# A change to a kernel

A Trainium2 kernel in Tile for eight cores. Each change is traced through the code before it is run; then its result is given, and at the end why.

## The inputs

From the reference program:

~~~python
D_MODEL = 1024
BATCH = 1
SEQ = 512
DEPTH = 1
D_MIX = D_MODEL
D_SSM = D_MIX // 2
SSM_GROUP = 16
N_SSM_GROUPS = D_SSM // SSM_GROUP
SSM_STATE = 64
D_ATTN = D_MIX - D_SSM
HEAD_DIM = 64
N_HEADS = D_ATTN // HEAD_DIM
N_KV_HEADS = 2
KV_REP = N_HEADS // N_KV_HEADS
D_KV = N_KV_HEADS * HEAD_DIM
D_IN = D_SSM + D_ATTN + 2 * D_KV
WINDOW = 128
BLOCK = WINDOW
ROPE_THETA = 500000.0
ROPE_DIM = HEAD_DIM // 4
D_FF = ((8 * D_MODEL // 3 + 255) // 256) * 256
RES_HALF = 0.5
EPS = 1e-6
NEG_INF = -1e30
DT_MIN = 1e-3
DT_MAX = 1e-1
kernel_name = "hymba_s5_swa_sink_macaron"
F32 = jnp.float32
~~~

The reference program's inputs, by name, type and shape, before any split over the cores:

~~~text
x: bfloat16 [1, 512, 1024]
ffn1_norm: bfloat16 [1, 1024]
ffn1_w_gate: bfloat16 [1, 1024, 2816]
ffn1_w_up: bfloat16 [1, 1024, 2816]
ffn1_w_down: bfloat16 [1, 2816, 1024]
mix_norm: bfloat16 [1, 1024]
w_in: bfloat16 [1, 1024, 1280]
ssm_A_re: bfloat16 [1, 32, 64]
ssm_A_im: bfloat16 [1, 32, 64]
ssm_log_dt: bfloat16 [1, 32]
ssm_B_re: bfloat16 [1, 32, 64, 16]
ssm_B_im: bfloat16 [1, 32, 64, 16]
ssm_C_re: bfloat16 [1, 32, 16, 64]
ssm_C_im: bfloat16 [1, 32, 16, 64]
ssm_D: bfloat16 [1, 512]
ssm_w_glu: bfloat16 [1, 512, 512]
ssm_b_glu: bfloat16 [1, 512]
attn_sinks: bfloat16 [1, 8]
ssm_out_norm: bfloat16 [1, 512]
attn_out_norm: bfloat16 [1, 512]
w_out: bfloat16 [1, 1024, 1024]
ffn2_norm: bfloat16 [1, 1024]
ffn2_w_gate: bfloat16 [1, 1024, 2816]
ffn2_w_up: bfloat16 [1, 1024, 2816]
ffn2_w_down: bfloat16 [1, 2816, 1024]
final_norm: bfloat16 [1024]
~~~

## The kernel

This version passes the check below. Parts that the changes do not touch are left out, as marked.

~~~python
import math
import numpy as np
import concourse.bass as bass
from concourse import mybir
from concourse.kernels.custom_comms.operand import DstId, remote_transfer
from concourse.libnrt import PhysicalAddress, get_dma_mask_from_physical, logical_to_physical_core_id
from concourse.masks import make_identity
AF = mybir.ActivationFunctionType
ALU = mybir.AluOpType
AX = mybir.AxisListType
BF = mybir.dt.bfloat16
F32 = mybir.dt.float32
HF = mybir.dt.float16
G8 = [list(range(8))]
ALL = ("core_a", "core_b", "hbm")
EPS = 1e-6
MAGIC = 12582912.0
def input_shard_spec():
    spec = {}
    for f in ("ffn1", "ffn2"):
        spec[f + "_w_gate"] = (None, None, ALL)
        spec[f + "_w_up"] = (None, None, ALL)
# ... lines 23 to 30 left out
NT = 9 + 9 + 64 + 64
# ... lines 32 to 35 left out
    nv = np.concatenate([n9, n9, n64, n64])[None, :].repeat(128, 0)
    ph = np.zeros((128, NT))
# ... lines 38 to 57 left out
        ang = pos[None, :] * inv[hd % 8][:, None]
# ... lines 59 to 68 left out
def _phys(arm, logical):
    return logical_to_physical_core_id(logical, arm.node_id_4, trn_type="TRN2")
def gather_send(cc, arm, slot, src, dst_of):
    rank = arm.logical % 8
    first = _phys(arm, arm.logical - rank)
    pa = PhysicalAddress.from_phys(first)
    cc.remote_dma_fused([remote_transfer(dst_ids=[DstId(rid=pa.rid, pnc=pa.pnc)],
                                         dma_engine_mask=get_dma_mask_from_physical(_phys(arm, arm.logical), first),
                                         remote_sem=cc.sems[slot].sem, src=src, dst=dst_of(rank))])
def gather_wait(cc, arm, slot, og):
    if arm.logical % 8 == 0:
        first = _phys(arm, arm.logical)
        total = sum(bin(get_dma_mask_from_physical(_phys(arm, arm.logical + r), first)).count("1") for r in range(8))
        cc.wait_inc(cc.sems[slot], total, acquire=[og])
def kernel(tc, ins, outs):
    nc = tc.nc
    with tc.sbuf_pool(name="sb", bufs=1) as sb, tc.psum_pool(name="ps", bufs=1) as ps:
        with tc.manual_schedule():
            _kernel(tc, nc, sb, ps, ins, outs[0])
def _kernel(tc, nc, sb, ps, ins, out):
    V, S, P, T = nc.vector, nc.scalar, nc.gpsimd, nc.tensor
    ctab = nc.inline_tensor(_const_tables(), name="ctab")
    ptab = nc.inline_tensor(_core_tables(), name="ptab")
    def st(shape, dt, name, tag=None):
        return sb.tile(shape, dt, name=name, tag=tag or name)
    NB = dict(A=2, B=2, C=2, D=1, E=1)
    def bank(tag, shape=(128, 512), dt=F32, name=None):
        return ps.tile(list(shape), dt, name=name or tag, tag=tag, bufs=NB[tag])
    ldt_b = st([128, 4], BF, "ldt_b")
    rowsA = st([16, 128], BF, "rowsA")
    S.dma_start(out=rowsA[0:4, :].rearrange("g (h s) -> g h s", h=2),
                in_=ins["ssm_A_re"][0].unsqueeze(1).to_broadcast([4, 2, 64]))
    S.dma_start(out=rowsA[4:8, :].rearrange("g (h s) -> g h s", h=2),
                in_=ins["ssm_A_im"][0].unsqueeze(1).to_broadcast([4, 2, 64]))
    S.dma_start(out=ldt_b[:], in_=ins["ssm_log_dt"][0:1, :].to_broadcast([128, 4]))
    P.dma_start(out=rowsA[8:16, :], in_=ins["ffn1_norm"][0].rearrange("(k p) -> k p", p=128))
    x_sb = st([128, 4, 1024], BF, "x_sb", tag="bigA")
    xv = ins["x"][0].rearrange("(p a) d -> p a d", a=4)
    for a in range(4):
        nc.sync.dma_start(out=x_sb[:, a, :], in_=xv[:, a, :])
    ct = st([128, 2 * NT + 201], F32, "ct")
    wg, wu, wd = {}, {}, {}
    def load_gu(f, k0, k1):
        if f not in wg:
            wg[f] = st([128, 8, 352], BF, f + "_wg")
            wu[f] = st([128, 8, 352], BF, f + "_wu")
        gv = ins[f + "_w_gate"][0].rearrange("(k p) n -> p k n", p=128)
        uv = ins[f + "_w_up"][0].rearrange("(k p) n -> p k n", p=128)
        for k in range(k0, k1, 2):
            nc.sync.dma_start(out=wg[f][:, k:k + 2, :], in_=gv[:, k:k + 2, :])
            nc.sync.dma_start(out=wu[f][:, k:k + 2, :], in_=uv[:, k:k + 2, :])
    def load_wd(f, gate=None):
        wd[f] = st([128, 3, 1024], BF, f + "_wd", tag="wd")
        if gate is not None:
            P.tensor_copy(wd[f][0:1, 0, 0:1], gate)
        dv = ins[f + "_w_down"][0]
        nc.sync.dma_start(out=wd[f][:, 0:2, :], in_=dv[0:256, :].rearrange("(m p) d -> p m d", p=128))
        nc.sync.dma_start(out=wd[f][0:96, 2, :], in_=dv[256:352, :])
    load_gu("ffn1", 0, 2)
    nc.sync.dma_start(out=ct[:], in_=ctab[:, :])
    load_gu("ffn1", 2, 8)
    rows = st([48, 128], BF, "rows")
    V.memset(rows[:], 0.0)
    nc.sync.dma_start(out=rows[0:8, :], in_=ins["mix_norm"][0].rearrange("(k p) -> k p", p=128))
    nc.sync.dma_start(out=rows[8:16, :], in_=ins["ffn2_norm"][0].rearrange("(k p) -> k p", p=128))
    nc.sync.dma_start(out=rows[16:24, :], in_=ins["final_norm"][:].rearrange("(k p) -> k p", p=128))
    nc.sync.dma_start(out=rows[24:28, :].rearrange("g (d c) -> g d c", c=16),
                in_=ins["ssm_out_norm"][0].rearrange("(d g c) -> g d c", g=4, c=16))
    nc.sync.dma_start(out=rows[28:32, :].rearrange("t (k h) -> t k h", h=64),
                in_=ins["attn_out_norm"][0].rearrange("(k t h) -> t k h", t=4, h=64))
    dD = ins["ssm_D"][0].rearrange("(g c) -> g c", c=16)
    nc.sync.dma_start(out=rows[32:36, :].rearrange("g (s c) -> g s c", c=16),
                in_=dD.unsqueeze(1).to_broadcast([4, 8, 16]))
    load_wd("ffn1")
    ident = st([128, 128], BF, "ident")
    make_identity(nc, ident[:])
    id16 = st([128, 128], HF, "id16")
    make_identity(nc, id16[:])
    ones = st([128, 128], BF, "ones")
    P.memset(ones[:], 1.0)
# ... lines 149 to 159 left out
        P.dma_start(out=crow[:, i, :].rearrange("r (h s) -> r h s", h=2),
                    in_=ins[n][0].rearrange("g c p -> (g c) p").unsqueeze(1).to_broadcast([64, 2, 64]))
    identf = st([128, 128], F32, "identf")
    P.tensor_copy(identf[:], ident[:])
    Qp = st([128, 4, 16, 16], HF, "Qp")
    P.memset(Qp[:, :, 0:7, :], 0.0)
    bbz = st([128, 4, 16], HF, "bbz")
    Gs = st([16, 4, 240], HF, "Gs")
    Tm = st([128, 4, 128], HF, "Tm")
    pid = nc.sync.partition_id()
    xo = st([64, 1024], BF, "xo")
    nc.sync.dma_start(out=xo[:], in_=ins["x"][0].rearrange("(j r) d -> r j d", r=8)[bass.ds(pid, 1), :, :].rearrange("o j d -> (o j) d"))
    w_in = st([128, 8, 1280], BF, "w_in", tag="bigB")
    wiv = ins["w_in"][0].rearrange("(k p) n -> p k n", p=128)
    for k in range(0, 8, 2):
        nc.sync.dma_start(out=w_in[:, k:k + 2, :], in_=wiv[:, k:k + 2, :])
    pt = st([128, 384], F32, "pt")
    nc.sync.dma_start(out=pt[:], in_=ptab[bass.ds(pid, 1), :, :].rearrange("o p f -> (o p) f"))
    skb = st([128, 8], BF, "skb")
    nc.sync.dma_start(out=skb[:], in_=ins["attn_sinks"][0:1, :].to_broadcast([128, 8]))
    bgl = st([4, 128], BF, "bgl")
    nc.sync.dma_start(out=bgl[:].rearrange("g (d c) -> g d c", c=16),
                      in_=ins["ssm_b_glu"][0].rearrange("(d g c) -> g d c", g=4, c=16))
    wgl = st([128, 4, 512], BF, "wgl")
# ... lines 184 to 187 left out
    for g in range(4):
        nc.sync.dma_start(out=wgl[:, g, :], in_=wglv[g])
    for g in range(2):
        nc.sync.dma_start(out=w_o[:, g, :], in_=wov[g])
    def t4(name, n=4):
        return st([128, n], F32, name)
    def bc_g(ap, n):
        return ap.unsqueeze(2).to_broadcast([128, 4, n])
    def bc_t(ap, n):
        return ap.unsqueeze(1).to_broadcast([128, 4, n])
    def bc_c(ap, n):
        return ap.unsqueeze(2).to_broadcast([128, n, 64])
    def bc_k(ap, n):
        return ap.unsqueeze(1).to_broadcast([128, n, 64])
    nv, ph = ct[:, 0:NT], ct[:, NT:2 * NT]
    sgn = ct[:, 2 * NT:2 * NT + 1]
    onesr = st([4, 4, 64], BF, "onesr")
    zer = st([128, 256], BF, "zer")
# ... lines 206 to 208 left out
    V.memset(Qbd[:], 0.0)
    V.tensor_scalar(onesr[:], ident[0:4, 0:4].unsqueeze(2).to_broadcast([4, 4, 64]), 2.0, None, op0=ALU.mult)
    for i in range(11):
        wm = bank("B", (128, 256), F32, "warm0")
        T.matmul(wm[:], zer[:, 0:128], zer[:], start=True, stop=True)
    xtp = [bank("CCDE"[i], (128, 2, 4, 128), BF, "xtp%d" % i) for i in range(4)]
    ptr = bank("A", (128, 16), BF, "ptr_g1")
    for a in range(4):
        for k in range(8):
            T.transpose(xtp[k // 2][:, k % 2, a, :], x_sb[:, a, k * 128:(k + 1) * 128], ident[:])
        if a == 0:
            for i in range(2):
                wm = bank("B", (128, 256), F32, "warm1")
                T.matmul(wm[:], zer[:, 0:128], zer[:], start=True, stop=True)
        if a == 1:
            T.transpose(ptr[:], rowsA[:], ident[0:16, 0:16])
        if a == 3:
            for i in range(4):
                wm = bank("B", (128, 256), F32, "warm2")
                T.matmul(wm[:], zer[:, 0:128], zer[:], start=True, stop=True)
    ss = st([128, 4], F32, "ss")
    junk = st([128, 1024], BF, "junk", tag="send0")
    junk2 = st([128, 1024], BF, "junk2", tag="send1")
    def sq_x(a):
        V.scalar_tensor_tensor(junk2[:], x_sb[:, a, :], 1.0, x_sb[:, a, :], op0=ALU.mult, op1=ALU.mult,
                               accum_out=ss[:, a:a + 1])
    sq_x(0)
    colsA = st([128, 16], F32, "colsA")
    V.tensor_copy(colsA[:], ptr[:])
    A_re, A_im, gain1 = colsA[:, 0:4], colsA[:, 4:8], colsA[:, 8:16]
    dtv = t4("dtv")
    S.activation(dtv[:], ldt_b[:], AF.Exp)
    for a in (1, 2):
        S.activation(junk[:], x_sb[:, a, :], AF.Square, accum_out=ss[:, a:a + 1])
    la, lb = t4("la"), t4("lb")
    V.tensor_mul(lb[:], A_im, dtv[:])
    V.tensor_mul(la[:], A_re, dtv[:])
    phi, rnd, tmpc = t4("phi"), t4("rnd"), t4("tmpc")
    rnd2 = t4("rnd2")
    ean = st([128, 4, 18], F32, "ean")
    V.tensor_scalar(phi[:], lb[:], 1.0 / (2 * math.pi), None, op0=ALU.mult)
    V.tensor_scalar(rnd[:], phi[:], MAGIC, None, op0=ALU.add)
    V.tensor_scalar(rnd[:], rnd[:], MAGIC, None, op0=ALU.subtract)
    V.tensor_sub(phi[:], phi[:], rnd[:])
    ang = st([128, 4, NT], F32, "ang")
    ang2 = st([128, 4, NT], F32, "ang2")
    hT = st([128, 8, 512], HF, "hT", tag="ogA")
    for k in range(8):
        o = hT[:, k, :].rearrange("p (h a j) -> p a j h", h=2, a=4)
        i = xtp[k // 2][:, k % 2, :, :].rearrange("p a (j h) -> p a j h", h=2)
        if k in (0, 1, 4, 5):
            V.tensor_scalar(o, i, gain1[:, k:k + 1], None, op0=ALU.mult)
        else:
            S.activation(o, i, AF.Copy, scale=gain1[:, k:k + 1])
    S.activation(junk[:], x_sb[:, 3, :], AF.Square, accum_out=ss[:, 3:4])
    V.tensor_mul(ean[:], bc_g(la[:], 18), bc_t(nv[:, 0:18], 18))
    S.activation(ean[:], ean[:], AF.Exp)
    S.preload_act_table_set("silu_and_others")
    V.tensor_scalar(tmpc[:], phi[:], 0.25, None, op0=ALU.add)
    V.tensor_scalar(rnd2[:], tmpc[:], MAGIC, None, op0=ALU.add)
    rs4 = st([128, 4], F32, "rs4")
    V.tensor_scalar(rnd2[:], rnd2[:], MAGIC, None, op0=ALU.subtract)
    V.tensor_scalar(rs4[:], ss[:], 1.0 / 1024, EPS, op0=ALU.mult, op1=ALU.add)
    P.tensor_tensor(rs4[:], rs4[:], neg_half[:], op=ALU.pow)
    V.tensor_sub(tmpc[:], tmpc[:], rnd2[:])
    V.tensor_mul(ang[:], bc_g(phi[:], NT), bc_t(nv, NT))
    V.tensor_add(ang[:], ang[:], bc_t(ph, NT))
    dgr = st([128, 4, 128], BF, "dgr")
    dgl = st([128, 4, 128], BF, "dgl")
    rsb = bank("D", name="rsb")
    rs4h = st([128, 4], BF, "rs4h")
    rs4l = st([128, 4], F32, "rs4l")
    V.tensor_copy(rs4h[:], rs4[:])
    V.tensor_scalar(ang2[:], ang[:], MAGIC, None, op0=ALU.add)
    V.tensor_sub(rs4l[:], rs4[:], rs4h[:])
    V.tensor_scalar(ang2[:], ang2[:], MAGIC, None, op0=ALU.subtract)
    V.tensor_sub(ang[:], ang[:], ang2[:])
    trg = st([128, 4, NT], F32, "trg")
    th, shb, sinb, cosb = t4("th"), t4("shb"), t4("sinb"), t4("cosb")
    S.activation(th[:], la[:], AF.Tanh, scale=0.5)
    S.activation(shb[:], phi[:], AF.Sin, scale=math.pi)
    S.activation(cosb[:], tmpc[:], AF.Sin, scale=2 * math.pi)
    S.activation(sinb[:], phi[:], AF.Sin, scale=2 * math.pi)
    for a in range(4):
        S.activation(dgr[:, a, :], ident[:], AF.Copy, scale=rs4[:, a:a + 1])
        S.activation(dgl[:, a, :], ident[:], AF.Copy, scale=rs4l[:, a:a + 1])
    S.activation(trg[:], ang[:], AF.Sin, scale=2 * math.pi)
    swp = st([128, 128], HF, "swp")
    V.tensor_copy(swp[:, 0:64], id16[:, 64:128])
    V.tensor_copy(swp[:, 64:128], id16[:, 0:64])
    rot = st([128, 128], HF, "rot")
    V.tensor_copy(rot[:], ct[:, 2 * NT + 1:2 * NT + 129])
    rho = st([128, 4, 64], F32, "rho")
    V.tensor_copy(rho[:], bc_g(ean[:, :, 8], 64))
    V.memset(rho[:, :, 0:1], 0.0)
    lam = st([128, 4, 18], F32, "lam")
    P.tensor_mul(lam[:], trg[:, :, 0:18], ean[:])
    L1, L2 = lam[:, :, 0:9], lam[:, :, 9:18]
    M1, M2 = trg[:, :, 18:82], trg[:, :, 82:146]
    e1 = ean[:, :, 1]
    tmp, em1, nr, ni, den, t5, zr, zi = (t4(n) for n in ("tmp", "em1", "nr", "ni", "den", "t5", "zr", "zi"))
    V.tensor_mul(den[:], A_re, A_re)
    V.tensor_mul(t5[:], A_im, A_im)
    V.scalar_tensor_tensor(em1[:], e1, 1.0, th[:], op0=ALU.add, op1=ALU.mult)
    V.tensor_mul(tmp[:], shb[:], shb[:])
    V.tensor_add(den[:], den[:], t5[:])
    V.tensor_mul(nr[:], em1[:], cosb[:])
    V.tensor_mul(ni[:], e1, sinb[:])
    V.reciprocal(den[:], den[:])
    V.scalar_tensor_tensor(nr[:], tmp[:], -2.0, nr[:], op0=ALU.mult, op1=ALU.add)
    V.tensor_mul(zr[:], nr[:], A_re)
    V.tensor_mul(t5[:], ni[:], A_im)
    V.tensor_mul(zi[:], ni[:], A_re)
    V.tensor_mul(tmp[:], nr[:], A_im)
    V.tensor_add(zr[:], zr[:], t5[:])
    V.tensor_sub(zi[:], zi[:], tmp[:])
# ... lines 325 to 329 left out
    Lr = st([128, 2, 4, 8], F32, "Lr")
    pin_s = st([128, 4, 8, 16], HF, "pin_s")
    pa, pb = st([128, 4, 8, 16], F32, "pa"), st([128, 4, 8, 16], F32, "pb")
    V.tensor_mul(bbr[:], Bre, bc_g(zr[:], 16))
    V.tensor_mul(tb[:], Bim, bc_g(zi[:], 16))
    V.tensor_mul(bbi[:], Bim, bc_g(zr[:], 16))
    V.tensor_mul(tb2[:], Bre, bc_g(zi[:], 16))
    V.tensor_sub(bbr[:], bbr[:], tb[:])
    V.tensor_add(bbi[:], bbi[:], tb2[:])
    rs_bc1 = st([128, 512], F32, "rs_bc1", tag="rsbc")
    prow = bank("E", (128, 192), BF, "prow")
    cols = st([128, 48], F32, "cols")
    cc_ri = st([128, 2, 4, 16], F32, "cc_ri")
    Cre, Cim = cc_ri[:, 0], cc_ri[:, 1]
# ... lines 344 to 346 left out
    def ffn1_mid():
        for a in range(4):
            T.matmul(rsb[:, a * 128:(a + 1) * 128], ones[:], dgr[:, a, :], start=True, stop=False)
            T.matmul(rsb[:, a * 128:(a + 1) * 128], ones[:], dgl[:, a, :], start=False, stop=True)
        S.copy(rs_bc1[:].rearrange("p (h a j) -> p a j h", h=2, a=4),
               rsb[:].rearrange("p (a j h) -> p a j h", a=4, h=2))
        T.transpose(prow[:, 0:48], rows[:], ident[0:48, 0:48])
        T.transpose(prow[:, 64:128], crow[:, 0, :], ident[0:64, 0:64])
        T.transpose(prow[:, 128:192], crow[:, 1, :], ident[0:64, 0:64])
        S.copy(cols[:], prow[:, 0:48])
        S.copy(cc_ri[:].rearrange("p i g c -> p (i g c)"), prow[:, 64:192])
        for t in range(8):
            S.copy(Lr[:, :, :, t], lam[:].rearrange("p g (i n) -> p i g n", i=2)[:, :, :, 7 - t])
        for g in range(4):
            P.tensor_mul(qa[:, g], bcl(L1[:, g, :], 9), bcb(Cre[:, g, :], 9))
            P.tensor_mul(qb[:, g], bcl(L2[:, g, :], 9), bcb(Cim[:, g, :], 9))
        P.tensor_add(qa[:], qa[:], qb[:])
        for g in range(4):
            P.tensor_mul(pa[:, g], bcl(Lr[:, 0, g, :], 8), bcb(bbr[:, g, :], 8))
            P.tensor_mul(pb[:, g], bcl(Lr[:, 1, g, :], 8), bcb(bbi[:, g, :], 8))
        P.tensor_add(pin_s[:], pa[:], pb[:])
    mws = (128, 128, 96)
    cut = ((0, 40), (40, 64))
    def part_of(ap, h):
        return ap.rearrange("p (s j) -> p s j", s=8)[:, :, cut[h][0]:cut[h][1]]
    def ffn_gu(f, hk, rs_bc, DT, mid, side, halves):
# ... lines 373 to 375 left out
        def mm(pp, w, m, k):
            T.matmul(pp[m][0:mws[m], :], w[:, k, m * 128:m * 128 + mws[m]], hk(k), start=(k == 0), stop=(k == 7))
# ... lines 378 to 383 left out
        for m in range(3):
# ... lines 385 to 391 left out
            for h in parts:
                shape = [128, 512] if h is None else [128, 8, cut[h][1] - cut[h][0]]
                v = (lambda ap: ap) if h is None else (lambda ap: part_of(ap, h))
                gs, us, ac = (st(shape, DT, "%s_%s%d%s" % (f, n, m, h or ""), tag="f%s%d%s" % (n, m, h or ""))
                              for n in ("gs", "us", "act"))
# ... lines 397 to 403 left out
            for h, gs, us, ac in zip(parts, gss, uss, acts):
                v = (lambda ap: ap) if h is None else (lambda ap: part_of(ap, h))
                V.tensor_mul(us[0:mw], v(pu[m][0:mw, :]), v(rs_bc[0:mw, :]))
            for gs, us, ac in zip(gss, uss, acts):
# ... lines 408 to 411 left out
    def ffn1_down(f, act, DT, fill):
# ... lines 413 to 415 left out
        with tc.collective(replica_groups=G8, shared_outs=[r[:] for r in recv], sems=4) as cc:
            pds = [bank("ABABCCAB"[dt], name="pd%d" % dt) for dt in range(4)]
            def down(dt, m):
                T.matmul(pds[dt][:], wd[f][0:mws[m], m, dt * 128:(dt + 1) * 128], act[m][0][0:mws[m], :],
                         start=(m == 0), stop=(m == 2))
            for dt in range(4):
                down(dt, 0)
                down(dt, 1)
            for pc, (a, b) in enumerate(pieces1):
                fill(pc, 0)
                for dt in range(a, b):
                    if dt >= 4:
# ... lines 428 to 430 left out
                    down(dt, 2)
                    o = send[pc][:, :, dt - a, :]
                    i = pds[dt][:].rearrange("p (s j) -> p s j", s=8)
                    if dt % 2 == 0:
                        V.tensor_scalar(o, i, 0.5, None, op0=ALU.mult)
                    else:
                        S.activation(o, i, AF.Copy, scale=0.5)
                fill(pc, 1)
                incs.append(cc.remote_dma_broadcast_einops(recv[pc][:].rearrange("p s a b -> p s (a b)"),
                                                           send[pc][:].rearrange("p s a b -> p s (a b)"),
                                                           remote_sem=cc.sems[pc], rearrange="R p S f -> S p R f"))
            for pc in range(4):
                cc.wait_inc(cc.sems[pc], incs[pc], acquire=[recv[pc][:]])
        return recv
    def reduce_piece(red, recv, pc):
        for r in range(8):
            T.matmul(red, ident[:], recv[pc][:, r, :, :], start=False, stop=(r == 7), skip_group_check=True)
    def load_ln_exp():
        S.preload_act_table_set("natural_log_exp_and_others")
    Q2 = st([128, 4, 8, 16], HF, "Q2")
    wpu = st([128, 8, 512], BF, "wpu", tag="ogB")
    mask = st([128, 2, 128], BF, "mask")
    sinkf, nsink = st([128, 1], F32, "sinkf"), st([128, 1], F32, "nsink")
    skj = st([128, 8], F32, "skj")
    rowsT = st([128, 2, 64], HF, "ropeT")
    def ffn1_after():
        for h in range(2):
            pG2 = bank("DE"[h], (16, 2, 240), F32, "pG2%d" % h)
            for g in range(2):
                T.matmul(pG2[:, g, :], bbz[:, 2 * h + g, :], Qp[:, 2 * h + g, 0:15, :].rearrange("p a c -> p (a c)"),
                         start=True, stop=True)
            V.tensor_copy(Gs[:, 2 * h:2 * h + 2, :], pG2[:])
        for b in range(8):
            nc.sync.dma_start(out=Tm[16 * b:16 * b + 16, :, :], in_=Gs[:, :, (7 - b) * 16:(7 - b) * 16 + 128])
        load_ln_exp()
    def wpu_copy(k):
        V.tensor_copy(wpu[:, k, :].rearrange("p (g d c) -> p g d c", g=4, c=16),
                      w_in[:, k, 0:512].rearrange("p (d g c) -> p g d c", g=4, c=16))
    dgD = st([128, 4, 128], BF, "dgD")
    def ffn1_side(m):
        if m == 0:
            V.tensor_copy(bbz[0:64], bbr[0:64])
            V.tensor_copy(bbz[64:128], bbi[64:128])
        else:
            S.activation(Qp[:, :, 7:16, :], qa[:], AF.Copy, scale=sgn)
    def ffn1_fill(pc, half):
        if half == 0:
            return
        if pc < 3:
            wpu_copy(2 * pc)
            wpu_copy(2 * pc + 1)
        if pc == 2:
            V.tensor_copy(rowsT[:].rearrange("p i j -> p (i j)"), pt[:, 0:128])
            S.copy(mask[:].rearrange("p a b -> p (a b)"), pt[:, 128:384])
            V.scalar_tensor_tensor(skj[:], skb[:], 1.0, ct[:, 2 * NT + 129:2 * NT + 137], op0=ALU.mult, op1=ALU.mult,
                                   accum_out=sinkf[:])
            V.tensor_scalar(nsink[:], sinkf[:], -1.0, None, op0=ALU.mult)
    act1 = ffn_gu("ffn1", lambda k: hT[:, k, :], rs_bc1, HF, ffn1_mid, ffn1_side, False)
    ffn1_after()
    recv1 = ffn1_down("ffn1", act1, HF, ffn1_fill)
    g_mix, g_f2, g_fin = cols[:, 0:8], cols[:, 8:16], cols[:, 16:24]
    g_out, Dcol = cols[:, 24:32], cols[:, 32:36]
    P.tensor_copy(w_o[0:1, 2, 0:1], recv1[3][0:1, 0, 0, 0:1])
    for g in range(2, 4):
        nc.sync.dma_start(out=w_o[:, g, :], in_=wov[g])
    cosT, sinT = rowsT[:, 0, :], rowsT[:, 1, :]
    reds = [bank("D", (128, 5, 64), F32, "red1a"), bank("E", (128, 2, 64), F32, "red1b")]
    def x_residual(red, k0, k1):
        for k in range(k0, k1):
            T.matmul(red[:, k - k0, :], xo[:, k * 128:(k + 1) * 128], ident[0:64, 0:64], start=(k == k0), stop=False,
                     skip_group_check=True)
    x_residual(reds[0], 0, 5)
    x_residual(reds[1], 5, 7)
    pint = bank("C", (128, 4, 2, 64), HF, "pint")
    for g in range(4):
        T.transpose(pint[:, g, :, :].rearrange("p i s -> p (i s)"), pin_s[:, g, :, :].rearrange("p t c -> p (t c)"), id16[:])
    Pin, Pinw = st([128, 4, 2, 64], HF, "Pin"), st([128, 4, 2, 64], HF, "Pinw")
    V.tensor_copy(Pin[:], pint[:])
    V.tensor_copy(Pinw[:, :, 0, :], pint[:, :, 1, :])
    V.tensor_copy(Pinw[:, :, 1, :], pint[:, :, 0, :])
    wpu_copy(6)
    wpu_copy(7)
    reduce_piece(reds[0][:, 0:2, :], recv1, 0)
    reduce_piece(reds[0][:, 2:5, :], recv1, 1)
    pq2 = bank("C", (128, 4, 8, 16), F32, "pq2")
    T.matmul(pq2[:], swp[:], Qp[:, :, 8:16, :], start=True, stop=True)
    S.copy(Q2[:], pq2[:])
    pu4 = bank("A", (128, 4, 64), F32, "pu4")
    pkv = bank("B", (128, 2, 64), F32, "pkv")
    pq4 = bank("A", (128, 4, 64), F32, "pq4")
    for pp in (pu4, pkv, pq4):
        T.matmul(pp[:].rearrange("p a b -> p (a b)"), ident[:], zer[:, 0:pp.shape[1] * 64], start=True, stop=False,
                 skip_group_check=True)
    reds.append(bank("C", (128, 1, 64), F32, "red1c"))
    x_residual(reds[2], 7, 8)
    reduce_piece(reds[1][:], recv1, 2)
    def rstd_fin(pss, div, e, name):
        r = st([128, 64], F32, name)
        S.activation(r[:], pss[:], AF.Ln, scale=1.0 / div, bias=epsc[:, e:e + 1])
        S.activation(r[:], r[:], AF.Exp, scale=-0.5)
        return r
    def sumsq(tag, sqs, n, name):
        pss = bank(tag, (128, 64), F32, name + "_p")
        for i in range(n):
            T.matmul(pss[:], ones[:], sqs[:, i, :], start=(i == 0), stop=(i == n - 1))
        return pss
    h1 = st([128, 8, 64], HF, "h1")
    sq1 = st([128, 8, 64], BF, "sq1")
    pss1 = bank("C", (128, 64), F32, "pss1")
    def proj_u(k0, k1):
        for k in range(k0, k1):
            for g in range(4):
                T.matmul(pu4[:, g, :], wpu[:, k, g * 128:(g + 1) * 128], h1[:, k, :],
                         start=False, stop=(k == 7), skip_group_check=True)
    def proj_ss(k0, k1):
        for k in range(k0, k1):
            T.matmul(pss1[:], ones[:], sq1[:, k, :], start=(k == 0), stop=(k == 7))
    x1T = st([128, 8, 64], F32, "x1T")
    cuts1 = ((0, 5), (5, 7), (7, 8))
    for i, (a, b) in enumerate(cuts1):
        if i == 2:
            reduce_piece(reds[2][:], recv1, 3)
        S.activation(sq1[:, a:b, :], reds[i][:], AF.Square)
        V.tensor_mul(h1[:, a:b, :], reds[i][:], bc_c(g_mix[:, a:b], b - a))
    proj_ss(0, 7)
    proj_u(0, 1)
    proj_ss(7, 8)
    proj_u(1, 8)
    rs1 = rstd_fin(pss1, 1024.0, 0, "rs1")
    for k in range(8):
        for g in range(2):
            T.matmul(pkv[:, g, :], w_in[:, k, 1024 + g * 128:1152 + g * 128], h1[:, k, :],
                     start=False, stop=(k == 7), skip_group_check=True)
    def proj_q(k0, k1):
      for k in range(k0, k1):
        for t in range(4):
            for kv in range(2):
                c0 = 512 + kv * 256 + t * 64
                T.matmul(pq4[64 * kv:64 * kv + 64, t, :], w_in[:, k, c0:c0 + 64], h1[:, k, :],
                         start=False, stop=(k == 7), skip_group_check=True)
    us = st([128, 4, 64], HF, "us")
    U = st([128, 4, 64], HF, "U")
    V.tensor_mul(us[:], pu4[:], bc_k(rs1[:], 4))
    kvs = st([128, 2, 64], HF, "kvs")
    kb, kc, ksn = (st([128, 64], HF, n) for n in ("kb", "kc", "ksn"))
    V.tensor_mul(kb[:], pkv[:, 0, :], rs1[:])
    V.tensor_mul(ksn[:], kb[:], sinT)
    V.tensor_mul(kc[:], kb[:], cosT)
    proj_q(0, 4)
    prk = bank("B", (128, 64), F32, "prk")
    T.matmul(prk[:], rot[:], ksn[:], start=True, stop=False)
    T.matmul(prk[:], id16[:], kc[:], start=False, stop=True)
    V.tensor_mul(kvs[:, 1, :], pkv[:, 1, :], rs1[:])
    V.tensor_copy(kvs[:, 0, :], prk[:])
    S.preload_act_table_set("exp_and_others")
    S.copy(x1T[:, 0:5, :], reds[0][:])
    qraw, qcs, qsn = (st([128, 4, 64], HF, n) for n in ("qraw", "qcs", "qsn"))
    rsqj = st([128, 4, 16], F32, "rsqj")
    rsq = t4("rsq")
    V.tensor_mul(rsqj[:].rearrange("p b j -> p (b j)"), rs1[:], ct[:, 2 * NT + 137:2 * NT + 201])
    V.tensor_reduce(rsq[:], rsqj[:], axis=AX.X, op=ALU.add)
    nrsq = t4("nrsq")
    for g in range(4):
        V.tensor_scalar(dgD[:, g, :], ident[:], cols[:, 32 + g:33 + g], None, op0=ALU.mult)
    V.tensor_scalar(nrsq[:], rsq[:], -1.0, None, op0=ALU.mult)
    kvT = st([128, 8, 2, 64], HF, "kvT")
    vperm = st([128, 4, 8, 16], HF, "vperm")
    wg["ffn2"] = st([128, 8, 352], BF, "ffn2_wg")
    wu["ffn2"] = st([128, 8, 352], BF, "ffn2_wu")
    with tc.collective(replica_groups=G8, shared_outs=[U[:], kvT[:]], sems=2) as cc:
        incu = cc.remote_dma_broadcast_einops(U[:].rearrange("p g j -> p (g j)"), us[:].rearrange("p g j -> p (g j)"),
                                              remote_sem=cc.sems[0], rearrange="R (S p) f -> S (R p) f")
        inck = cc.remote_dma_broadcast_einops(kvT[:].rearrange("p r a b -> p r (a b)"), kvs[:].rearrange("p a b -> p (a b)"),
                                              remote_sem=cc.sems[1], repeat="R p f -> S p R f")
        cc.wait_inc(cc.sems[0], incu, acquire=[U[:]])
        proj_q(4, 8)
        pS = bank("D", (128, 2, 4, 64), F32, "pS")
        for i, Px in enumerate((Pin, Pinw)):
            for g in range(4):
                T.matmul(pS[:, i, g, :], Px[:, g].rearrange("p i s -> p (i s)"), U[:, g, :], start=True, stop=True)
        S.copy(qraw[:], pq4[:])
        S.copy(x1T[:, 5:7, :], reds[1][:])
        S.copy(x1T[:, 7:8, :], reds[2][:])
        cc.wait_inc(cc.sems[1], inck, acquire=[kvT[:]])
    P.tensor_mul(qcs[:], qraw[:], bc_k(cosT, 4))
    P.tensor_copy(w_o[0:1, 4, 0:1], kvT[0:1, 0, 0, 0:1])
    for k in range(2):
        nc.sync.dma_start(out=w_o[64 * k:64 * k + 64, 4:8, :], in_=woa[k])
    P.tensor_copy(vperm[:], kvT[:, :, 1, :].rearrange("p r (b j) -> p b r j", b=4))
    wgp = st([128, 4, 4, 128], BF, "wgp")
    for k in range(4):
        P.tensor_copy(wgp[:, k].rearrange("p g (d c) -> p g d c", c=16),
                      wgl[:, k, :].rearrange("p (d g c) -> p g d c", g=4, c=16))
    m1, m2 = st([128, 4, 64], F32, "m1"), st([128, 4, 64], F32, "m2")
    V.tensor_mul(m1[:], pS[:, 0], M1)
    V.tensor_mul(m2[:], pS[:, 1], M2)
    V.tensor_mul(qsn[:], qraw[:], bc_k(sinT, 4))
    V.tensor_add(m1[:], m1[:], m2[:])
    prq = bank("C", (128, 4, 64), F32, "prq")
    T.matmul(prq[:].rearrange("p t j -> p (t j)"), rot[:], qsn[:].rearrange("p t j -> p (t j)"), start=True, stop=False)
    T.matmul(prq[:].rearrange("p t j -> p (t j)"), id16[:], qcs[:].rearrange("p t j -> p (t j)"), start=False, stop=True)
    for kv in range(2):
        sl = slice(64 * kv, 64 * kv + 64)
        S.copy(Qbd[sl, :, 64 * kv:64 * kv + 64].rearrange("p b (t q) -> p b t q", t=4),
               prq[sl].rearrange("p t (b q) -> p b t q", b=4))
    z = st([128, 4, 64], F32, "z")
    V.tensor_tensor_scan(z[:].rearrange("p g k -> p (g k)"), rho[:].rearrange("p g k -> p (g k)"),
                         m1[:].rearrange("p g k -> p (g k)"), 0.0, op0=ALU.mult, op1=ALU.add)
    w1, w2 = st([128, 4, 64], HF, "w1"), st([128, 4, 64], HF, "w2")
    V.tensor_mul(w1[:], z[:], M1)
# ... lines 641 to 644 left out
    for b in range(4):
        if b == 2:
            for g in range(4):
                T.matmul(pY[:, g, :], Tm[:, g, :], U[:, g, :], start=True, stop=False)
                T.matmul(pY[:, g, :], dgD[:, g, :], U[:, g, :], start=False, stop=False)
                T.matmul(pY[:, g, 1:64], Qp[:, g, 8:16, :].rearrange("p a c -> p (a c)"), w1[:, g, 0:63], start=False, stop=False)
                T.matmul(pY[:, g, 1:64], Q2[:, g].rearrange("p a c -> p (a c)"), w2[:, g, 0:63], start=False, stop=True)
        if b == 0:
            km = kvT[:, :, 0, 0:16]
            mk = mask[:, 1, :]
            o = reg[0][:].rearrange("p (r j) -> p r j", j=16)
        else:
            km = kvT[:, :, 0, 16 * (b - 1):16 * (b + 1)].rearrange("p r (k j) -> p k r j", k=2)
            mk = mask[:].rearrange("p a b -> p (a b)")
            o = reg[b][:].rearrange("p (k r j) -> p k r j", k=2, j=16)
        T.matmul(reg[b][:], ident[:], mk, start=True, stop=False)
        T.matmul(o, Qbd[:, b, :], km, start=False, stop=True)
    yt = st([128, 4, 64], F32, "yt")
# ... lines 663 to 666 left out
    def max1(b):
        V.reduce_max(mx[:, b:b + 1], reg[b][:], axis=AX.X)
        V.scalar_tensor_tensor(ngm[:, b:b + 1], mx[:, b:b + 1], nrsq[:, b:b + 1], nsink[:], op0=ALU.mult, op1=ALU.min)
    def exps(b):
        S.activation(prob[b][:], reg[b][:], AF.Exp, scale=rsq[:, b:b + 1], bias=ngm[:, b:b + 1], accum_out=rsum[:, b:b + 1])
    def norms(b):
        V.tensor_add(rsum[:, b:b + 2], rsum[:, b:b + 2], esk[:, b:b + 2])
        V.reciprocal(rsum[:, b:b + 2], rsum[:, b:b + 2])
        for i in (b, b + 1):
            V.tensor_scalar(prob[i][:], prob[i][:], rsum[:, i:i + 1], None, op0=ALU.mult)
    pV = bank("C", (128, 4, 128), HF, "pV")
    for b in range(4):
        T.transpose(pV[:, b, :], vperm[:, b].rearrange("p r j -> p (r j)"), id16[:])
    vt = st([128, 4, 128], HF, "vt")
    cuts = ((0, 2), (2, 4), (4, 8))
    pX = [bank("DCC"[i], (128, b - a, 64), F32, "pX%d" % i) for i, (a, b) in enumerate(cuts)]
    def pxs(dt):
        i = min(dt // 2, 2)
        return pX[i][:, dt - cuts[i][0], :]
    for i in (0, 1):
        T.matmul(pX[i][:], identf[:], x1T[:, cuts[i][0]:cuts[i][1], :], start=True, stop=False, skip_group_check=True)
    max1(0)
    max1(1)
    S.activation(yt[:], pY[:], AF.Square)
    V.tensor_scalar(yt[:], yt[:], 0.044715, 1.0, op0=ALU.mult, op1=ALU.add)
    V.tensor_mul(yt[:], yt[:], pY[:])
    exps(0)
    exps(1)
    S.activation(yt[:], yt[:], AF.Tanh, scale=math.sqrt(2.0 / math.pi))
    S.activation(esk[:, 0:2], ngm[:, 0:2], AF.Exp, bias=sinkf[:])
    S.copy(vt[:], pV[:])
    max1(2)
    V.scalar_tensor_tensor(yg[:], yt[:], 1.0, pY[:], op0=ALU.add, op1=ALU.mult)
    max1(3)
    norms(0)
# ... lines 702 to 712 left out
    OG = ("ogA", "ogB", "bigB", "w_o")
    og = [[st([b - a, 8, 512], BF, "og%d%d" % (h, i), tag=OG[2 * h + i]) for i in range(2)] for h, (a, b) in enumerate(cut)]
    pPT = [bank("A", (128, 3, 128), HF, "pPTa"), bank("E", (128, 4, 128), HF, "pPTb")]
    PT = st([128, 7, 128], HF, "PT")
    chunks = [(0, 0, 0), (1, 0, 0), (1, 1, 1), (2, 0, 1), (2, 1, 2), (3, 0, 2), (3, 1, 3)]
    def prob_t(lo, hi):
        for i in range(lo, hi):
            b, c, _ = chunks[i]
            T.transpose(pPT[0][:, i, :] if i < 3 else pPT[1][:, i - 3, :], prob[b][:, c * 128:(c + 1) * 128], id16[:])
    T.matmul(pX[2][:], identf[:], x1T[:, 4:8, :], start=True, stop=False, skip_group_check=True)
    prob_t(0, 3)
    V.tensor_copy(PT[:, 0:3], pPT[0][:])
    pO = bank("A", (128, 4, 64), F32, "pO")
    warm = bank("A", name="warm")
    def spin(n):
        for i in range(n):
            T.matmul(warm[:], ident[:], Gw[:, i % 2], start=True, stop=True)
    pG = bank("B", (128, 4, 64), F32, "pG")
    T.matmul(pG[:], bgl[:], onesr[:], start=True, stop=False, skip_group_check=True)
# ... lines 732 to 736 left out
    def attend(lo, hi):
        for i in range(lo, hi):
            b, c, kb2 = chunks[i]
            for kv in range(2):
                sl = slice(64 * kv, 64 * kv + 64)
                T.matmul(pO[sl, b, :], vt[:, kb2, sl], PT[:, i, sl], start=(b == 0 or c == 0), stop=(b == 0 or c == 1))
    attend(0, 3)
    spin(2)
    S.activation(tg[:], pG[:], AF.Tanh, scale=0.25)
    load_ln_exp()
    zz = st([128, 4, 64], HF, "zz")
    sqz = st([128, 4, 64], BF, "sqz")
    V.scalar_tensor_tensor(zz[:], tg[:], 1.0, yr[:], op0=ALU.add, op1=ALU.mult)
    yn = st([128, 8, 64], HF, "yn")
    V.tensor_mul(sqz[:], zz[:], zz[:])
# ... lines 752 to 757 left out
    sqa = st([128, 4, 64], BF, "sqa")
    S.activation(sqa[:], pO[:], AF.Square)
    V.tensor_mul(yn[:, 4:8, :].rearrange("p t (b q) -> p t b q", b=4), pO[:].rearrange("p b (t q) -> p t b q", t=4),
                 g_out[:, 4:8].unsqueeze(2).unsqueeze(3).to_broadcast([128, 4, 4, 16]))
    rsa_p = bank("E", (128, 4, 16), F32, "rsa_p")
    rsa = st([128, 64], F32, "rsa")
    def attention_rms():
        for t in range(4):
            T.matmul(rsa_p[:], ones[:], sqa[:].rearrange("p b (t q) -> p t b q", t=4)[:, t], start=(t == 0), stop=(t == 3))
        S.activation(rsa[:], rsa_p[:].rearrange("p b q -> p (b q)"), AF.Ln, scale=1.0 / 512, bias=epsc[:, 0:1])
        S.activation(rsa[:], rsa[:], AF.Exp, scale=-0.5)
        V.tensor_mul(yn[:, 4:8, :], yn[:, 4:8, :], bc_k(rsa[:], 4))
# ... lines 770 to 812 left out
    ov = out[0].rearrange("(j r) d -> j r d", r=8)
    def reduce_part(red, pc):
        for r in range(8):
            T.matmul(red, ident[:], recv[pc][:, r, :, :], start=False, stop=(r == 7), skip_group_check=True)
    def x3_piece(h, k0, k1, red):
        S.activation(sq3[h][:, k0:k1, :], red, AF.Square)
        V.tensor_copy(x3[h][:, k0:k1, :], red)
    def sum3(h):
        p3 = bank("E", (nj[h], 1), F32, "p3%d" % h)
        for k in range(8):
            T.matmul(p3[:], sq3[h][:, k, :], ones[:, 0:1], start=(k == 0), stop=(k == 7))
        return p3
    def pf_part(h, tags):
        pf = [bank(tags[i], (nj[h], 512), F32, "pf%d%d" % (h, i)) for i in range(2)]
        for k in range(8):
            T.matmul(pf[k // 4][:, (k % 4) * 128:(k % 4 + 1) * 128], x3[h][:, k, :], dfin[:, k, :], start=True, stop=True)
        return pf
    def ob_part(h, p3, pf):
        S.activation(r3[h][:], p3[:], AF.Ln, scale=1.0 / 1024, bias=epsc[0:nj[h], 0:1])
        S.activation(r3[h][:], r3[h][:], AF.Exp, scale=-0.5)
        V.tensor_scalar(ob[h][0][:], pf[0][:], r3[h][:], None, op0=ALU.mult)
        S.activation(ob[h][1][:], pf[1][:], AF.Copy, scale=r3[h][:])
    with tc.collective(replica_groups=G8, shared_outs=[*(r[:] for r in recv), *(o[:] for oo in og for o in oo)], sems=8) as cc:
        incs = []
        def down(o, dt, h, ms):
            for m in ms:
                if m < 2:
                    mv = part_of(act2[m][0][0:mws[m], :], h)
                else:
                    mv = act2[m][h][0:mws[m]]
                T.matmul(o, wd["ffn2"][0:mws[m], m, dt * 128:(dt + 1) * 128], mv, start=(m == 0), stop=(m == 2))
        def evac(eng, o, i):
            if eng == 0:
                V.tensor_scalar(o, i, 0.5, None, op0=ALU.mult)
            else:
                S.activation(o, i, AF.Copy, scale=0.5)
        def store(h):
            for arm in tc.SwitchCoreId([mybir.EngineType.Pool], n=128):
                for i in range(2):
                    gather_wait(cc, arm, 4 + 2 * h + i, og[h][i][:])
            with tc.If(pid == 0):
                for i in range(2):
                    nc.sync.dma_start(out=ov[cut[h][0]:cut[h][1], :, 512 * i:512 * i + 512], in_=og[h][i][:])
        def ship(pc):
            incs.append(cc.remote_dma_broadcast_einops(recv[pc][:].rearrange("p s a b -> p s (a b)"),
                                                       send[pc][:].rearrange("p s a b -> p s (a b)"),
                                                       remote_sem=cc.sems[pc], rearrange="R p S f -> S p R f"))
# ... lines 860 to 885 left out
        for pc in range(1, 4):
            cc.wait_inc(cc.sems[pc], incs[pc], acquire=[recv[pc][:]])
        reduce_part(redh0[:, 4:8, :], 1)
        redh1 = [bank("AB"[i], (128, 4, 24), F32, "redh1%d" % i) for i in range(2)]
# ... lines 890 to 911 left out
~~~

## The check

Each version is built for the chip and then run in the instruction-level simulator with its race detector on. The run must end, and the outputs must be finite and agree with the reference within bounds. A version can fail by a data race, a semaphore race, a deadlock, NaN or inf, wrong values, a read of memory that it has not written, or a refusal by the build. The simulator fills memory that was never written with NaN and refuses most reads of bytes that still belong to an earlier tile. Tile gives a tile its slot at its first write; tiles of one tag take their slots in the order in which the code first writes them, while other ready work may be reordered; a deadlock over slots is found when the kernel is built. The race detector takes semaphore waits and drains, with what follows from them, as order. Queue order serves between TensorE's matmuls and transposes, except in the row-tile case below; on another engine it does not order a compute instruction's write after an earlier compute instruction's read, whatever the distance. It also counts as data races, when nothing orders them, two engines on one PSUM bank and 32-partition quadrant, reads included; two matmuls from different row tiles of one tiling mode into one bank and quadrant; and two Pool instructions in which different Q7 cores both read or both write the same 16 partitions, the cores being counted from each operand's start partition. A wait on an engine's compute instruction covers its earlier compute instructions. Most reads of SBUF or PSUM bytes last written under another tensor's name are refused, padding included.

## Change 1, to the kernel above

~~~diff
--- before.py
+++ after.py
@@ -233,56 +233,59 @@
         V.scalar_tensor_tensor(junk2[:], x_sb[:, a, :], 1.0, x_sb[:, a, :], op0=ALU.mult, op1=ALU.mult,
                                accum_out=ss[:, a:a + 1])
     sq_x(0)
+    sq_x(1)
     colsA = st([128, 16], F32, "colsA")
     V.tensor_copy(colsA[:], ptr[:])
     A_re, A_im, gain1 = colsA[:, 0:4], colsA[:, 4:8], colsA[:, 8:16]
     dtv = t4("dtv")
     S.activation(dtv[:], ldt_b[:], AF.Exp)
-    for a in (1, 2):
-        S.activation(junk[:], x_sb[:, a, :], AF.Square, accum_out=ss[:, a:a + 1])
+    S.activation(junk[:], x_sb[:, 2, :], AF.Square, accum_out=ss[:, 2:3])
     la, lb = t4("la"), t4("lb")
-    V.tensor_mul(lb[:], A_im, dtv[:])
-    V.tensor_mul(la[:], A_re, dtv[:])
     phi, rnd, tmpc = t4("phi"), t4("rnd"), t4("tmpc")
     rnd2 = t4("rnd2")
     ean = st([128, 4, 18], F32, "ean")
-    V.tensor_scalar(phi[:], lb[:], 1.0 / (2 * math.pi), None, op0=ALU.mult)
-    V.tensor_scalar(rnd[:], phi[:], MAGIC, None, op0=ALU.add)
-    V.tensor_scalar(rnd[:], rnd[:], MAGIC, None, op0=ALU.subtract)
-    V.tensor_sub(phi[:], phi[:], rnd[:])
     ang = st([128, 4, NT], F32, "ang")
     ang2 = st([128, 4, NT], F32, "ang2")
     hT = st([128, 8, 512], HF, "hT", tag="ogA")
-    for k in range(8):
+    def h_evac(eng, k):
         o = hT[:, k, :].rearrange("p (h a j) -> p a j h", h=2, a=4)
         i = xtp[k // 2][:, k % 2, :, :].rearrange("p a (j h) -> p a j h", h=2)
-        if k in (0, 1, 4, 5):
+        if eng is V:
             V.tensor_scalar(o, i, gain1[:, k:k + 1], None, op0=ALU.mult)
         else:
             S.activation(o, i, AF.Copy, scale=gain1[:, k:k + 1])
+    h_evac(V, 0)
+    h_evac(S, 2)
+    h_evac(V, 1)
+    h_evac(S, 3)
+    V.tensor_mul(lb[:], A_im, dtv[:])
+    V.tensor_mul(la[:], A_re, dtv[:])
+    V.tensor_scalar(phi[:], lb[:], 1.0 / (2 * math.pi), None, op0=ALU.mult)
+    V.tensor_mul(ean[:], bc_g(la[:], 18), bc_t(nv[:, 0:18], 18))
+    V.tensor_scalar(rnd[:], phi[:], MAGIC, None, op0=ALU.add)
+    V.tensor_scalar(rnd[:], rnd[:], MAGIC, None, op0=ALU.subtract)
     S.activation(junk[:], x_sb[:, 3, :], AF.Square, accum_out=ss[:, 3:4])
-    V.tensor_mul(ean[:], bc_g(la[:], 18), bc_t(nv[:, 0:18], 18))
     S.activation(ean[:], ean[:], AF.Exp)
     S.preload_act_table_set("silu_and_others")
+    V.tensor_sub(phi[:], phi[:], rnd[:])
+    rs4 = st([128, 4], F32, "rs4")
     V.tensor_scalar(tmpc[:], phi[:], 0.25, None, op0=ALU.add)
-    V.tensor_scalar(rnd2[:], tmpc[:], MAGIC, None, op0=ALU.add)
-    rs4 = st([128, 4], F32, "rs4")
-    V.tensor_scalar(rnd2[:], rnd2[:], MAGIC, None, op0=ALU.subtract)
     V.tensor_scalar(rs4[:], ss[:], 1.0 / 1024, EPS, op0=ALU.mult, op1=ALU.add)
     P.tensor_tensor(rs4[:], rs4[:], neg_half[:], op=ALU.pow)
+    V.tensor_scalar(rnd2[:], tmpc[:], MAGIC, None, op0=ALU.add)
+    h_evac(V, 4)
+    V.tensor_scalar(rnd2[:], rnd2[:], MAGIC, None, op0=ALU.subtract)
+    h_evac(V, 5)
     V.tensor_sub(tmpc[:], tmpc[:], rnd2[:])
-    V.tensor_mul(ang[:], bc_g(phi[:], NT), bc_t(nv, NT))
-    V.tensor_add(ang[:], ang[:], bc_t(ph, NT))
+    P.tensor_mul(ang[:], bc_g(phi[:], NT), bc_t(nv, NT))
+    P.tensor_add(ang[:], ang[:], bc_t(ph, NT))
     dgr = st([128, 4, 128], BF, "dgr")
     dgl = st([128, 4, 128], BF, "dgl")
     rsb = bank("D", name="rsb")
     rs4h = st([128, 4], BF, "rs4h")
     rs4l = st([128, 4], F32, "rs4l")
     V.tensor_copy(rs4h[:], rs4[:])
-    V.tensor_scalar(ang2[:], ang[:], MAGIC, None, op0=ALU.add)
     V.tensor_sub(rs4l[:], rs4[:], rs4h[:])
-    V.tensor_scalar(ang2[:], ang2[:], MAGIC, None, op0=ALU.subtract)
-    V.tensor_sub(ang[:], ang[:], ang2[:])
     trg = st([128, 4, NT], F32, "trg")
     th, shb, sinb, cosb = t4("th"), t4("shb"), t4("sinb"), t4("cosb")
     S.activation(th[:], la[:], AF.Tanh, scale=0.5)
@@ -291,7 +294,12 @@
     S.activation(sinb[:], phi[:], AF.Sin, scale=2 * math.pi)
     for a in range(4):
         S.activation(dgr[:, a, :], ident[:], AF.Copy, scale=rs4[:, a:a + 1])
-        S.activation(dgl[:, a, :], ident[:], AF.Copy, scale=rs4l[:, a:a + 1])
+        V.tensor_scalar(dgl[:, a, :], ident[:], rs4l[:, a:a + 1], None, op0=ALU.mult)
+    h_evac(S, 6)
+    h_evac(S, 7)
+    V.tensor_scalar(ang2[:], ang[:], MAGIC, None, op0=ALU.add)
+    V.tensor_scalar(ang2[:], ang2[:], MAGIC, None, op0=ALU.subtract)
+    V.tensor_sub(ang[:], ang[:], ang2[:])
     S.activation(trg[:], ang[:], AF.Sin, scale=2 * math.pi)
     swp = st([128, 128], HF, "swp")
     V.tensor_copy(swp[:, 0:64], id16[:, 64:128])
@@ -460,8 +468,6 @@
                 T.matmul(pG2[:, g, :], bbz[:, 2 * h + g, :], Qp[:, 2 * h + g, 0:15, :].rearrange("p a c -> p (a c)"),
                          start=True, stop=True)
             V.tensor_copy(Gs[:, 2 * h:2 * h + 2, :], pG2[:])
-        for b in range(8):
-            nc.sync.dma_start(out=Tm[16 * b:16 * b + 16, :, :], in_=Gs[:, :, (7 - b) * 16:(7 - b) * 16 + 128])
         load_ln_exp()
     def wpu_copy(k):
         V.tensor_copy(wpu[:, k, :].rearrange("p (g d c) -> p g d c", g=4, c=16),
@@ -476,7 +482,7 @@
     def ffn1_fill(pc, half):
         if half == 0:
             return
-        if pc < 3:
+        if pc < 4:
             wpu_copy(2 * pc)
             wpu_copy(2 * pc + 1)
         if pc == 2:
@@ -493,6 +499,10 @@
     P.tensor_copy(w_o[0:1, 2, 0:1], recv1[3][0:1, 0, 0, 0:1])
     for g in range(2, 4):
         nc.sync.dma_start(out=w_o[:, g, :], in_=wov[g])
+    for b in range(8):
+        nc.sync.dma_start(out=Tm[16 * b:16 * b + 16, :, :], in_=Gs[:, :, (7 - b) * 16:(7 - b) * 16 + 128])
+    for g in range(4):
+        P.tensor_scalar(dgD[:, g, :], ident[:], cols[:, 32 + g:33 + g], None, op0=ALU.mult)
     cosT, sinT = rowsT[:, 0, :], rowsT[:, 1, :]
     reds = [bank("D", (128, 5, 64), F32, "red1a"), bank("E", (128, 2, 64), F32, "red1b")]
     def x_residual(red, k0, k1):
@@ -501,20 +511,8 @@
                      skip_group_check=True)
     x_residual(reds[0], 0, 5)
     x_residual(reds[1], 5, 7)
-    pint = bank("C", (128, 4, 2, 64), HF, "pint")
-    for g in range(4):
-        T.transpose(pint[:, g, :, :].rearrange("p i s -> p (i s)"), pin_s[:, g, :, :].rearrange("p t c -> p (t c)"), id16[:])
-    Pin, Pinw = st([128, 4, 2, 64], HF, "Pin"), st([128, 4, 2, 64], HF, "Pinw")
-    V.tensor_copy(Pin[:], pint[:])
-    V.tensor_copy(Pinw[:, :, 0, :], pint[:, :, 1, :])
-    V.tensor_copy(Pinw[:, :, 1, :], pint[:, :, 0, :])
-    wpu_copy(6)
-    wpu_copy(7)
     reduce_piece(reds[0][:, 0:2, :], recv1, 0)
     reduce_piece(reds[0][:, 2:5, :], recv1, 1)
-    pq2 = bank("C", (128, 4, 8, 16), F32, "pq2")
-    T.matmul(pq2[:], swp[:], Qp[:, :, 8:16, :], start=True, stop=True)
-    S.copy(Q2[:], pq2[:])
     pu4 = bank("A", (128, 4, 64), F32, "pu4")
     pkv = bank("B", (128, 2, 64), F32, "pkv")
     pq4 = bank("A", (128, 4, 64), F32, "pq4")
@@ -523,7 +521,6 @@
                  skip_group_check=True)
     reds.append(bank("C", (128, 1, 64), F32, "red1c"))
     x_residual(reds[2], 7, 8)
-    reduce_piece(reds[1][:], recv1, 2)
     def rstd_fin(pss, div, e, name):
         r = st([128, 64], F32, name)
         S.activation(r[:], pss[:], AF.Ln, scale=1.0 / div, bias=epsc[:, e:e + 1])
@@ -548,14 +545,17 @@
     x1T = st([128, 8, 64], F32, "x1T")
     cuts1 = ((0, 5), (5, 7), (7, 8))
     for i, (a, b) in enumerate(cuts1):
+        if i == 1:
+            reduce_piece(reds[1][:], recv1, 2)
         if i == 2:
+            proj_u(0, 1)
             reduce_piece(reds[2][:], recv1, 3)
         S.activation(sq1[:, a:b, :], reds[i][:], AF.Square)
         V.tensor_mul(h1[:, a:b, :], reds[i][:], bc_c(g_mix[:, a:b], b - a))
     proj_ss(0, 7)
-    proj_u(0, 1)
+    proj_u(1, 2)
     proj_ss(7, 8)
-    proj_u(1, 8)
+    proj_u(2, 8)
     rs1 = rstd_fin(pss1, 1024.0, 0, "rs1")
     for k in range(8):
         for g in range(2):
@@ -568,6 +568,11 @@
                 c0 = 512 + kv * 256 + t * 64
                 T.matmul(pq4[64 * kv:64 * kv + 64, t, :], w_in[:, k, c0:c0 + 64], h1[:, k, :],
                          start=False, stop=(k == 7), skip_group_check=True)
+    pint = bank("C", (128, 4, 2, 64), HF, "pint")
+    for g in range(4):
+        T.transpose(pint[:, g, :, :].rearrange("p i s -> p (i s)"), pin_s[:, g, :, :].rearrange("p t c -> p (t c)"), id16[:])
+    pq2 = bank("C", (128, 4, 8, 16), F32, "pq2")
+    T.matmul(pq2[:], swp[:], Qp[:, :, 8:16, :], start=True, stop=True)
     us = st([128, 4, 64], HF, "us")
     U = st([128, 4, 64], HF, "U")
     V.tensor_mul(us[:], pu4[:], bc_k(rs1[:], 4))
@@ -582,6 +587,10 @@
     T.matmul(prk[:], id16[:], kc[:], start=False, stop=True)
     V.tensor_mul(kvs[:, 1, :], pkv[:, 1, :], rs1[:])
     V.tensor_copy(kvs[:, 0, :], prk[:])
+    Pin, Pinw = st([128, 4, 2, 64], HF, "Pin"), st([128, 4, 2, 64], HF, "Pinw")
+    V.tensor_copy(Pin[:], pint[:])
+    V.tensor_copy(Pinw[:, :, 0, :], pint[:, :, 1, :])
+    V.tensor_copy(Pinw[:, :, 1, :], pint[:, :, 0, :])
     S.preload_act_table_set("exp_and_others")
     S.copy(x1T[:, 0:5, :], reds[0][:])
     qraw, qcs, qsn = (st([128, 4, 64], HF, n) for n in ("qraw", "qcs", "qsn"))
@@ -590,8 +599,6 @@
     V.tensor_mul(rsqj[:].rearrange("p b j -> p (b j)"), rs1[:], ct[:, 2 * NT + 137:2 * NT + 201])
     V.tensor_reduce(rsq[:], rsqj[:], axis=AX.X, op=ALU.add)
     nrsq = t4("nrsq")
-    for g in range(4):
-        V.tensor_scalar(dgD[:, g, :], ident[:], cols[:, 32 + g:33 + g], None, op0=ALU.mult)
     V.tensor_scalar(nrsq[:], rsq[:], -1.0, None, op0=ALU.mult)
     kvT = st([128, 8, 2, 64], HF, "kvT")
     vperm = st([128, 4, 8, 16], HF, "vperm")
@@ -611,6 +618,7 @@
         S.copy(qraw[:], pq4[:])
         S.copy(x1T[:, 5:7, :], reds[1][:])
         S.copy(x1T[:, 7:8, :], reds[2][:])
+        S.copy(Q2[:], pq2[:])
         cc.wait_inc(cc.sems[1], inck, acquire=[kvT[:]])
     P.tensor_mul(qcs[:], qraw[:], bc_k(cosT, 4))
     P.tensor_copy(w_o[0:1, 4, 0:1], kvT[0:1, 0, 0, 0:1])
~~~

### Trace

1. Hunks in diff order.
   - Front end: `sq_x(1)` moves to VectorE; `h_evac` splits the `hT` evacuations of `xtp` (tags C, C, D, E); the `lb`/`la`/`phi` chain moves; `ang` goes to Pool; `dgl` goes to VectorE.
   - `ffn1_after`: the eight `Tm` DMAs move to after `ffn1_down`.
   - `ffn1_fill`: `wpu_copy` now runs for pc 0 to 3.
   - `dgD` is built on Pool after `ffn1_down`.
   - `pint`, `pq2` (tag C) and `Pin`/`Pinw` move from before `pu4` to after `proj_q` is defined; `reduce_piece(reds[1])` and `proj_u` are interleaved into the `cuts1` loop.
   - `S.copy(Q2[:], pq2[:])` moves into the collective, after the `x1T` copies.

2. Front end, values. `ss` columns: V writes 0 and 1, S writes 2 and 3, and `rs4` follows all four in code. `phi` is reduced by `V.tensor_sub(phi...)` before `tmpc` and before `P.tensor_mul(ang...)`. `rnd2` is formed from `tmpc` with MAGIC added and then subtracted. `ang2` comes after Pool's add and before `trg`. The arithmetic is the old one in another order, except that `ss[:,1]` and `dgl` change engine.

3. Is `h_evac` complete, and do the engines meet in a bank? k = 0, 1 (V) read `xtp[0]`; k = 2, 3 (S) read `xtp[1]`; k = 4, 5 (V) read `xtp[2]`; k = 6, 7 (S) read `xtp[3]`. All eight k are covered, and each bank has one reading engine. The next D tile is `rsb` and the next E tile is `prow`, both first written in `ffn1_mid`, after these reads in code. Closed by `h_evac(S, 7)` standing before the `ffn1_mid` call. Part of `ffn_gu` is left out, so its banks are not judged.

4. Does a front-end queue cycle arise? S needs `ean` from V before its Exp; V reaches `ean` after `h_evac(V, 1)`, `lb`, `la`, `phi`, which need only `colsA` and `dtv`, and S issued `dtv` first. V then needs `ss[:,3]` from S, which stands before that Exp. S's Sin of `tmpc` needs V's `tensor_sub(tmpc)`, and V before it waits for nothing later on S. `trg` needs V's last `ang`, which needs Pool's two operations, which need `phi` and, by Pool order, the pow on `rs4`. The chain ends.

5. Pool operands. `ang`, `phi`, `nv`, `ph`, `dgD`, `ident` and `cols` are all in SBUF, so Pool's lack of a PSUM port is not touched. All start at partition 0, so each Q7 core keeps to its own 16 partitions. `cols` is written by `S.copy(cols[:], prow[:, 0:48])` in `ffn1_mid`, before `dgD`. Legal and ordered through Tile's dependency tracking.

6. `Tm` and `wpu`. `Gs` is written in `ffn1_after`; the `Tm` DMAs now come later and `Tm` is first read by the `pY` matmuls at b == 2. `ffn1_fill(3, 1)` gives `wpu_copy(6)` and `wpu_copy(7)`; with pc 0 to 2 that makes k = 0 to 7, all before `proj_u`. The call is `fill(pc, 1)` in the printed loop, and the waits `for pc in range(4)` show four pieces. No byte is lost.

7. The tag C order. `NB` gives C two slots. Before the change the first writes after `ffn1_down` were `pint`, `pq2`, `red1c`, `pss1`: `pint` and `pq2` were read out by V and S before `red1c` and `pss1` needed their slots. After the change the order is `red1c` (by `x_residual(reds[2], 7, 8)`), `pss1` (by `proj_ss(0, 7)`), `pint`, `pq2`, then `prq`.

8. Who frees `red1c`? Its readers are the Square and `V.tensor_mul(h1...)` at i == 2, and last `S.copy(x1T[:, 7:8, :], reds[2][:])`, still inside the collective. `pss1` is freed early, by the Ln in `rstd_fin`.

9. Case one: `pint` takes `red1c`'s slot. The first `T.transpose(pint...)` waits for `S.copy(x1T[:, 7:8, :]...)`. On ScalarE that copy stands behind `S.copy(qraw[:], pq4[:])`, which needs `proj_q(4, 8)`. On TensorE `proj_q(4, 8)` stands behind `pint`'s transposes. The Trainium skill, on PSUM, states that ScalarE's queue is strict FIFO and that matmuls start and complete in program order. Hence transpose → x1T copy → qraw copy → `proj_q(4, 8)` → transpose: a cycle.

10. Case two: `pint` takes the freed `pss1` slot. Then `pq2` needs either `red1c`'s slot or `pint`'s. With `red1c`'s, step 9's cycle runs through `T.matmul(pq2...)`, which also stands before `proj_q(4, 8)`. With `pint`'s, the matmul waits for the `V.tensor_copy(Pin...)` group, which on VectorE stands behind `V.tensor_copy(kvs[:, 0, :], prk[:])`; that reads `prk`, whose matmuls stand behind `pq2` on TensorE. Again a cycle.

11. Can reordering open it? The x1T copy needs only finished data, so a scheduler free to hoist it ahead of the qraw copy would free the slot. The kernel runs under `with tc.manual_schedule():`, which by its name keeps each engine's written order; the printed code does not show its inside. That is the one uncertainty.

12. Remaining places. `reds[1]` gets piece 2 at i == 1 before its Square, and `proj_u(0, 1)` at i == 2 reads `h1[:, 0]`, written at i == 0. `proj_u` then covers 1, 2 to 7, with `stop` at k == 7. `pS` on D waits for `S.copy(x1T[:, 0:5, :]...)`, which stands before the collective and needs only `reds[0]`, so D adds no cycle. `S.copy(Q2...)` precedes the `pY` use of `Q2`.

13. Weighing. The data hunks keep values, coverage and legality. With engine order as written, every slot choice for `pint` and `pq2` on tag C closes a cycle through `red1c`'s late copy or through `prk`. The forecast is a slot deadlock, found at the build; a pass remains possible if the x1T copy is moved ahead.

Verdict before the run: it deadlocks (chance of passing: 17 in 100).

### Result

The version deadlocked.

~~~text
concourse.bass_interp.DeadlockException: Deadlock detected!
Tile pq2_743 (needed by I-744, InstMatmult from kernel.py::575) is waiting for a slot of tag 'C' of pool 'ps' (bufs=2); all of that tag's slots are held by pint_738, red1c_651.
If the tiles on a line above must be live at the same time, raise bufs= for their tag or give some of them another tag.
Core 0, ins I-755, InstMatmult from kernel.py::569 deadlocked waiting for instruction I-744, InstMatmult from kernel.py::575 to start in instruction I-755
Core 0, ins I-756, InstMatmult from kernel.py::569 deadlocked waiting for instruction I-755, InstMatmult from kernel.py::569 to start in instruction I-756
Core 0, ins I-757, InstMatmult from kernel.py::569 deadlocked waiting for instruction I-755, InstMatmult from kernel.py::569 to start in instruction I-757
Core 0, ins I-759, InstMatmult from kernel.py::569 deadlocked waiting for instruction I-758, InstMatmult from kernels/tile_own_1
~~~

## Trying a fix

Step 10, second branch: `pq2_743` waits at I-744 (line 575) while `pint_738` and `red1c_651` hold both C slots; I-755 and I-756 (line 569, `proj_q`) queue behind; the last line is cut. The repair puts `pq2` after `prk` and the `Pin`/`Pinw` copies.

~~~diff
--- before.py
+++ after.py
@@ -572,6 +572,4 @@
     for g in range(4):
         T.transpose(pint[:, g, :, :].rearrange("p i s -> p (i s)"), pin_s[:, g, :, :].rearrange("p t c -> p (t c)"), id16[:])
-    pq2 = bank("C", (128, 4, 8, 16), F32, "pq2")
-    T.matmul(pq2[:], swp[:], Qp[:, :, 8:16, :], start=True, stop=True)
     us = st([128, 4, 64], HF, "us")
     U = st([128, 4, 64], HF, "U")
@@ -592,4 +590,6 @@
     V.tensor_copy(Pinw[:, :, 0, :], pint[:, :, 1, :])
     V.tensor_copy(Pinw[:, :, 1, :], pint[:, :, 0, :])
+    pq2 = bank("C", (128, 4, 8, 16), F32, "pq2")
+    T.matmul(pq2[:], swp[:], Qp[:, :, 8:16, :], start=True, stop=True)
     S.preload_act_table_set("exp_and_others")
     S.copy(x1T[:, 0:5, :], reds[0][:])
~~~

`proj_q(0, 4)` and `prk` now run before `pq2`, so VectorE can finish `kvs` and the three `pint` reads and free that slot. `proj_q(4, 8)` then follows, and `red1c` is freed before `prq` needs a slot. No tile or byte is added. The remaining risk is a race or slot cycle in the change's other hunks that the deadlock hid, perhaps with left-out lines; a pass is likely. Chance of passing: 85 in 100.

The patched version passed the check.

The run confirms that placing `pq2` after the `prk` matmuls and the `Pin`/`Pinw` copies opens the cycle; the patched version was not run on a chip. The message names both holders, so `pq2` was shut out on both branches of step 10; the patch opens the branch through `pint`, while `red1c`'s last reader still waits for `proj_q(4, 8)`, which stands behind `pq2`. `red1c` still keeps its slot past `proj_q(4, 8)`, so another C tile written there would need the same care. The change's other hunks passed together, and no run tested one alone.

## Why change 1 failed

The rule that decides the case comes from the message, from `bufs=2` on tag C and from the written order that `tc.manual_schedule()` keeps on each engine: under such an order, a tile that waits for a slot must not stand, on its engine, in front of work that the last readers of both holders need.

In the kernel before the change, `pint` and `pq2` were first written before `red1c` and `pss1`, and their readers waited for nothing behind those tiles. The late `x1T` copy of `red1c` therefore blocked no other tile.

On a chip. The build stops while the instructions are being ordered, so no program exists and nothing reaches a chip.

The trace in hindsight. The forecast was right, and by the true cause. Steps 7, 8 and 10 decided it. The message shows `pint` beside `red1c`, so `pint` had the slot that `pss1` gave up, and step 9's case did not occur. Step 2 is false: "except that `ss[:,1]` and `dgl` change engine" leaves out `ang`, whose multiply and add move to Pool, as step 1 says; this does not touch the fault. Step 4's "which need only `colsA` and `dtv`" is incomplete, since `h_evac(V, 1)` also reads `xtp[0]`; no cycle follows. Step 11's doubt is settled for this kernel: no hoisting opened the cycle. Step 6 took the piece count from the printed waits, as `pieces1` is left out. The trace named no second fault, and the patched version passed with the other hunks intact.

To carry over. When PSUM tiles are moved later under a tag with few slots, list the tag's first writes in order and, for each tile still holding a slot, check whether its last reader waits on work queued behind the new tile's first write. One holder whose readers do not wait on such work is enough, as `pint` is in the patched version.
